# Prologue constant loads reordered with the identity first, gate-quarter schedule redistributed, unused semaphores and helpers removed

A Trainium2 kernel in raw Bass, reviewed for correctness before it was run.

## The reference

~~~python
import math
import jax, jax.numpy as jnp
from jax import lax
import numpy as np
D_MODEL = 1024
BATCH = 1
SEQ = 2048
DEPTH = 1
DEC_BATCH = 8
DEC_SEQ = 4
PAST_LEN = 8192
PAGE_SIZE = 128
N_META = 16
EPS = 1e-6
HEAD_DIM = 64
N_HEADS_A = D_MODEL // 2 // HEAD_DIM
N_KV_HEADS = N_HEADS_A // 4
GROUP = N_HEADS_A // N_KV_HEADS
WINDOW = 128
BLOCK = 128
ROPE_THETA = 10000.0
SWA_CACHE = min(WINDOW, PAST_LEN)
DK = 128
DV = 128
N_HEADS_B = D_MODEL // 2 // DV
CONV_W = 4
CHUNK = 64
D_FF = -(-8 * D_MODEL // (3 * 256)) * 256
Q_A = N_HEADS_A * HEAD_DIM
KV_A = N_KV_HEADS * HEAD_DIM
QK_B = N_HEADS_B * DK
V_B = N_HEADS_B * DV
CONV_DIM = 2 * QK_B + V_B
IN_SIZES = (Q_A, KV_A, KV_A, CONV_DIM, V_B, N_HEADS_B, N_HEADS_B, 2 * D_MODEL)
IN_DIM = sum(IN_SIZES)
kernel_name = 'hybrid_swa_sink_gated_deltanet_step'
def _rms_norm(x, w):
    xf = x.astype(jnp.float32)
    y = xf * lax.rsqrt(jnp.mean(xf * xf, axis=-1, keepdims=True) + EPS)
    return (y * w.astype(jnp.float32)).astype(x.dtype)
def _gated_rms_norm(o, z, w):
    of = o.astype(jnp.float32)
    y = of * lax.rsqrt(jnp.mean(of * of, axis=-1, keepdims=True) + EPS) * w.astype(jnp.float32)
    return (y * jax.nn.silu(z.astype(jnp.float32))).astype(z.dtype)
def _l2norm(x):
    return x * lax.rsqrt(jnp.sum(x * x, axis=-1, keepdims=True) + EPS)
def _rope(x, pos):
    half = HEAD_DIM // 2
    inv = ROPE_THETA ** (-jnp.arange(half, dtype=jnp.float32) / half)
    ang = pos.astype(jnp.float32)[:, None] * inv[None, :]
    cos = jnp.cos(ang)[None, :, None, :]
    sin = jnp.sin(ang)[None, :, None, :]
    xf = x.astype(jnp.float32)
    x1, x2 = xf[..., :half], xf[..., half:]
    return jnp.concatenate([x1 * cos - x2 * sin, x2 * cos + x1 * sin], axis=-1).astype(x.dtype)
def _sink_softmax(s, sinks, mask):
    sk = sinks.astype(jnp.float32).reshape(N_KV_HEADS, GROUP, 1, 1)
    s = jnp.where(mask, s, -jnp.inf)
    m = jnp.maximum(jnp.max(s, axis=-1, keepdims=True), sk)
    p = jnp.exp(s - m)
    return p / (jnp.sum(p, axis=-1, keepdims=True) + jnp.exp(sk - m))
def _swa_prompt(q, k, v, sinks):
    B, T = q.shape[:2]
    nb = -(-T // BLOCK)
    pad = ((0, 0), (0, nb * BLOCK - T), (0, 0), (0, 0))
    qb = jnp.pad(q, pad).reshape(B, nb, BLOCK, N_KV_HEADS, GROUP, HEAD_DIM)
    kb = jnp.pad(k, pad).reshape(B, nb, BLOCK, N_KV_HEADS, HEAD_DIM)
    vb = jnp.pad(v, pad).reshape(B, nb, BLOCK, N_KV_HEADS, HEAD_DIM)
    def band(x):
        prev = jnp.concatenate([jnp.zeros_like(x[:, :1]), x[:, :-1]], axis=1)
        return jnp.concatenate([prev, x], axis=2)
    kband, vband = band(kb), band(vb)
    qi = jnp.arange(BLOCK)[:, None]
    kj = jnp.arange(2 * BLOCK)[None, :]
    rel = qi + BLOCK - kj
    in_win = (rel >= 0) & (rel <= WINDOW)
    first = jnp.arange(nb)[:, None, None] == 0
    mask = in_win[None] & ~(first & (kj < BLOCK)[None])
    s = jnp.einsum('bnqkgd,bnskd->bnkgqs', qb, kband, preferred_element_type=jnp.float32) * (HEAD_DIM ** -0.5)
    p = _sink_softmax(s, sinks, mask[None, :, None, None])
    o = jnp.einsum('bnkgqs,bnskd->bnqkgd', p.astype(v.dtype), vband)
    return o.reshape(B, nb * BLOCK, Q_A)[:, :T]
def _swa_sample(q, k, v, k_past, v_past, sinks):
    B, L = q.shape[:2]
    kc = jnp.concatenate([k_past.astype(k.dtype), k], axis=1)
    vc = jnp.concatenate([v_past.astype(v.dtype), v], axis=1)
    qg = q.reshape(B, L, N_KV_HEADS, GROUP, HEAD_DIM)
    qi = jnp.arange(L)[:, None]
    kj = jnp.arange(SWA_CACHE + L)[None, :]
    rel = qi + SWA_CACHE - kj
    mask = (rel >= 0) & (rel <= WINDOW)
    s = jnp.einsum('bqkgd,bskd->bkgqs', qg, kc, preferred_element_type=jnp.float32) * (HEAD_DIM ** -0.5)
    p = _sink_softmax(s, sinks, mask)
    o = jnp.einsum('bkgqs,bskd->bqkgd', p.astype(v.dtype), vc).reshape(B, L, Q_A)
    return o, kc[:, -SWA_CACHE:], vc[:, -SWA_CACHE:]
def _short_conv(u, past, w):
    T = u.shape[1]
    up = jnp.concatenate([past.astype(u.dtype), u], axis=1)
    y = up[:, 0:T] * w[0]
    for i in range(1, CONV_W):
        y = y + up[:, i:i + T] * w[i]
    return jax.nn.silu(y), up[:, T:]
def _gated_delta_chunk(S, q, k, v, g, beta):
    L = q.shape[2]
    gc = jnp.cumsum(g, axis=-1)
    incl = jnp.tril(jnp.ones((L, L), dtype=bool))
    strict = jnp.tril(jnp.ones((L, L), dtype=bool), -1)
    diff = gc[..., :, None] - gc[..., None, :]
    decay = jnp.where(incl, jnp.exp(jnp.where(incl, diff, 0.0)), 0.0)
    kk = jnp.einsum('bhid,bhjd->bhij', k, k)
    a_mat = jnp.where(strict, beta[..., :, None] * decay * kk, 0.0) + jnp.eye(L, dtype=jnp.float32)
    eg = jnp.exp(gc)
    rhs = beta[..., None] * (v - eg[..., None] * jnp.einsum('bhid,bhde->bhie', k, S))
    u = lax.linalg.triangular_solve(a_mat, rhs, left_side=True, lower=True, unit_diagonal=True)
    qk = jnp.einsum('bhid,bhjd->bhij', q, k) * decay
    o = eg[..., None] * jnp.einsum('bhid,bhde->bhie', q, S) + jnp.einsum('bhij,bhje->bhie', qk, u)
    w_last = jnp.exp(gc[..., -1:] - gc)
    S_new = jnp.exp(gc[..., -1])[..., None, None] * S + jnp.einsum('bhjd,bhj,bhje->bhde', k, w_last, u)
    return S_new, o
def _delta_prompt(S0, q, k, v, g, beta):
    m = N_META
    S, o_meta = _gated_delta_chunk(S0, q[:, :, :m], k[:, :, :m], v[:, :, :m], g[:, :, :m], beta[:, :, :m])
    def to_chunks(x):
        x = x[:, :, m:]
        B, H, T = x.shape[:3]
        x = x.reshape((B, H, T // CHUNK, CHUNK) + x.shape[3:])
        return jnp.moveaxis(x, 2, 0)
    xs = (to_chunks(q), to_chunks(k), to_chunks(v), to_chunks(g), to_chunks(beta))
    S, o = lax.scan(lambda c, t: _gated_delta_chunk(c, *t), S, xs)
    o = jnp.moveaxis(o, 0, 2)
    o = o.reshape(o.shape[0], o.shape[1], -1, DV)
    return S, jnp.concatenate([o_meta, o], axis=2)
def _layer(h, pos, k_past, v_past, s0, conv_past, w, prompt):
    (norm_mix, w_in, conv_w, a_log, dt_bias, sinks, gdn_norm,
     w_oa, w_ob, w_out, norm_ffn, w_gate, w_up, w_down) = w
    B, T, _ = h.shape
    xn = _rms_norm(h, norm_mix)
    split_idx = np.cumsum(IN_SIZES)[:-1].tolist()
    qa, ka, va, qkv_b, z, a, b, gate_logits = jnp.split(xn @ w_in, split_idx, axis=-1)
    qa = _rope(qa.reshape(B, T, N_HEADS_A, HEAD_DIM), pos)
    ka = _rope(ka.reshape(B, T, N_KV_HEADS, HEAD_DIM), pos)
    va = va.reshape(B, T, N_KV_HEADS, HEAD_DIM)
    if prompt:
        oa = _swa_prompt(qa, ka, va, sinks)
        k_state, v_state = ka[:, -SWA_CACHE:], va[:, -SWA_CACHE:]
    else:
        oa, k_state, v_state = _swa_sample(qa, ka, va, k_past, v_past, sinks)
    cb, conv_state = _short_conv(qkv_b, conv_past, conv_w)
    qb, kb, vb = jnp.split(cb, [QK_B, 2 * QK_B], axis=-1)
    def heads(x, d):
        return jnp.swapaxes(x.reshape(B, T, N_HEADS_B, d), 1, 2).astype(jnp.float32)
    qb = _l2norm(heads(qb, DK)) * (DK ** -0.5)
    kb = _l2norm(heads(kb, DK))
    vb = heads(vb, DV)
    beta = jnp.swapaxes(jax.nn.sigmoid(b.astype(jnp.float32)), 1, 2)
    g = jnp.swapaxes(-jnp.exp(a_log.astype(jnp.float32))
                     * jax.nn.softplus(a.astype(jnp.float32) + dt_bias.astype(jnp.float32)), 1, 2)
    if prompt:
        s_new, ob = _delta_prompt(s0.astype(jnp.float32), qb, kb, vb, g, beta)
    else:
        s_new, ob = _gated_delta_chunk(s0.astype(jnp.float32), qb, kb, vb, g, beta)
    ob = jnp.swapaxes(ob, 1, 2).astype(h.dtype)
    ob = _gated_rms_norm(ob, z.reshape(B, T, N_HEADS_B, DV), gdn_norm).reshape(B, T, V_B)
    ga, gb = jnp.split(jax.nn.sigmoid(gate_logits), 2, axis=-1)
    h = h + (ga * (oa @ w_oa) + gb * (ob @ w_ob)) @ w_out
    hn = _rms_norm(h, norm_ffn)
    h = h + (jax.nn.silu(hn @ w_gate) * (hn @ w_up)) @ w_down
    return h, k_state, v_state, s_new.astype(h.dtype), conv_state
def setup_inputs(seed: int = 0) -> dict:
    key = jax.random.key(seed)
    ks = jax.random.split(key, 24)
    f32 = jnp.float32
    def nrm(k, shape, scale):
        return jax.random.normal(k, shape, f32) * scale
    dt = jnp.exp(jax.random.uniform(ks[11], (DEPTH, N_HEADS_B), f32, math.log(1e-3), math.log(1e-1)))
    return {
        'x_prompt': nrm(ks[0], (BATCH, SEQ, D_MODEL), 1.0),
        'x_sample': nrm(ks[1], (DEC_BATCH, DEC_SEQ, D_MODEL), 1.0),
        'cache_swa_k': nrm(ks[2], (DEPTH, DEC_BATCH, SWA_CACHE, N_KV_HEADS, HEAD_DIM), 1.0),
        'cache_swa_v': nrm(ks[3], (DEPTH, DEC_BATCH, SWA_CACHE, N_KV_HEADS, HEAD_DIM), 1.0),
        'state_delta': nrm(ks[4], (DEPTH, DEC_BATCH, N_HEADS_B, DK, DV), 0.1),
        'state_conv': nrm(ks[5], (DEPTH, DEC_BATCH, CONV_W - 1, CONV_DIM), 1.0),
        'meta_tokens': nrm(ks[6], (N_META, D_MODEL), 1.0),
        'norm_mix': 1.0 + nrm(ks[7], (DEPTH, D_MODEL), 0.02),
        'w_in': nrm(ks[8], (DEPTH, D_MODEL, IN_DIM), D_MODEL ** -0.5),
        'conv_w': nrm(ks[9], (DEPTH, CONV_W, CONV_DIM), CONV_W ** -0.5),
        'a_log': jnp.log(jax.random.uniform(ks[10], (DEPTH, N_HEADS_B), f32, 1.0, 16.0)),
        'dt_bias': dt + jnp.log(-jnp.expm1(-dt)),
        'sinks': nrm(ks[12], (DEPTH, N_HEADS_A), 0.5),
        'gdn_norm': 1.0 + nrm(ks[13], (DEPTH, DV), 0.02),
        'w_oa': nrm(ks[14], (DEPTH, Q_A, D_MODEL), Q_A ** -0.5),
        'w_ob': nrm(ks[15], (DEPTH, V_B, D_MODEL), V_B ** -0.5),
        'w_out': nrm(ks[16], (DEPTH, D_MODEL, D_MODEL), D_MODEL ** -0.5),
        'norm_ffn': 1.0 + nrm(ks[17], (DEPTH, D_MODEL), 0.02),
        'w_gate': nrm(ks[18], (DEPTH, D_MODEL, D_FF), D_MODEL ** -0.5),
        'w_up': nrm(ks[19], (DEPTH, D_MODEL, D_FF), D_MODEL ** -0.5),
        'w_down': nrm(ks[20], (DEPTH, D_FF, D_MODEL), D_FF ** -0.5),
        'norm_final': 1.0 + nrm(ks[21], (D_MODEL,), 0.02),
    }
def reference(x_prompt, x_sample, cache_swa_k, cache_swa_v, state_delta, state_conv,
              meta_tokens, norm_mix, w_in, conv_w, a_log, dt_bias, sinks, gdn_norm,
              w_oa, w_ob, w_out, norm_ffn, w_gate, w_up, w_down, norm_final):
    B = x_prompt.shape[0]
    meta = jnp.broadcast_to(meta_tokens.astype(x_prompt.dtype)[None], (B, N_META, D_MODEL))
    hp = jnp.concatenate([meta, x_prompt], axis=1)
    hs = x_sample
    pos_p = jnp.arange(hp.shape[1], dtype=jnp.int32)
    pos_s = PAST_LEN + jnp.arange(hs.shape[1], dtype=jnp.int32)
    kp_l, vp_l, sp_l, cp_l = [], [], [], []
    ks_l, vs_l, ss_l, cs_l = [], [], [], []
    for l in range(DEPTH):
        w = (norm_mix[l], w_in[l], conv_w[l], a_log[l], dt_bias[l], sinks[l], gdn_norm[l],
             w_oa[l], w_ob[l], w_out[l], norm_ffn[l], w_gate[l], w_up[l], w_down[l])
        s0_p = jnp.zeros((B, N_HEADS_B, DK, DV), jnp.float32)
        c0_p = jnp.zeros((B, CONV_W - 1, CONV_DIM), hp.dtype)
        hp, kp, vp, sp, cp = _layer(hp, pos_p, None, None, s0_p, c0_p, w, True)
        hs, kn, vn, sn, cn = _layer(hs, pos_s, cache_swa_k[l], cache_swa_v[l], state_delta[l], state_conv[l], w, False)
        kp_l.append(kp); vp_l.append(vp); sp_l.append(sp); cp_l.append(cp)
        ks_l.append(kn); vs_l.append(vn); ss_l.append(sn); cs_l.append(cn)
    y_prompt = _rms_norm(hp, norm_final)[:, N_META:]
    y_sample = _rms_norm(hs, norm_final)
    return (y_prompt, y_sample,
            jnp.stack(kp_l), jnp.stack(vp_l), jnp.stack(sp_l), jnp.stack(cp_l),
            jnp.stack(ks_l), jnp.stack(vs_l), jnp.stack(ss_l), jnp.stack(cs_l))
_drawn_inputs = setup_inputs
def setup_inputs(seed=0):
    import zlib
    import numpy as np
    out = dict(_drawn_inputs(seed))
    spreads = {}
    factors = {'sinks': 167.185, 'gdn_norm': 8.0, 'norm_ffn': 4.048, 'norm_final': 20.779}
    for name, (base, spread) in spreads.items():
        noise = np.random.default_rng([zlib.crc32(name.encode()), seed]).standard_normal(out[name].shape)
        drawn = base * np.exp(spread * noise) if base else spread * noise
        out[name] = __import__('jax').numpy.asarray(drawn.astype(out[name].dtype))
    for name, factor in factors.items():
        out[name] = (out[name] * factor).astype(out[name].dtype)
    return out
~~~

## The kernel before

This version passed the check below.

Parts that the change does not touch are left out, as marked.

~~~python
import numpy as np
import concourse.bass as bass
from concourse import mybir
F32, F32R = mybir.dt.float32, mybir.dt.float32r
ALU, ACT = mybir.AluOpType, mybir.ActivationFunctionType
AX = mybir.AxisListType
P = 128
DM, SEQ, DFF = 1024, 2048, 2816
NMETA, NB, NL = 16, 8, 4
NS = NMETA + NB * NL
NG, NT = 4, 4
GROWS = NT * P
W = NS + GROWS
KD = DM // P
HD, NHA, NKV, GQ = 64, 8, 2, 4
WIN = 128
NH = 4
CH = 64
KVAB = 2 * NKV * HD + 2 * NH
NCONV = 12
CW = 4
PAST = 8192
EPS = 1e-6
SCALE = HD ** -0.5
BIG = 1e30
FFC, FFK = 2, DFF // P // 2
LEVELS = (1, 2, 4, 8, 16, 32)
SLEVELS = (1, 2, 4, 8)
QUARTERS = (1, 2, 2, 0, 0, 1, 1, 1, 1, 1, 1, 0, 1, 1, 1, 1, 0, 1)
assert sum(QUARTERS) * NT == 64
IN_DELTA = dict(inputs=2, scores=(3, 8), exp=(5, 10), transposes=(6, 11), values=(7, 13))
IN_DELTA_S = dict(inputs=1, scores=(2, 6), exp=(3, 7), transposes=(4, 8), values=(5, 13))
SMALL_AT = 3
assert SMALL_AT + NHA < NCONV
IN_CONV = dict(inputs=4, scores=(5, 7), exp=(5, 7), transposes=(6, 8), values=(7, 9))
C_Q, C_CONV, C_Z, C_A, C_GATE = 0, 768, 2304, 2816, 2824
UNITS = ([("a1", i) for i in range(4)] + [("a2", i) for i in range(3)] + [("conv", j) for j in range(NCONV)]
         + [("gate", j) for j in range(16)] + [("z", j) for j in range(4)]
         + [(s, i) for i in range(4) for s in ("oa", "ob")]
         + [("out", i) for i in range(8)])
for _c in range(FFC):
    UNITS += [(s, _c * FFK + j) for j in range(FFK) for s in ("wg", "wu")]
    UNITS += [("down", _c * 12 + i) for i in range(12)]
UNIT_AT = {u: n for n, u in enumerate(UNITS)}
NU = len(UNITS)
RAW, HL, AHEAD = 2, 3, 2
PRE = 2
assert PRE == RAW == HL - 1 and NU % HL == 0 and NU % RAW == 1
CONST = {}
def const_columns():
    i = np.arange(P)[:, None]
    j = np.arange(P)[None, :]
    parts = [("ident", np.eye(P))]
    def chunked(tag, n, cid):
        same = cid[:, None] == cid[None, :]
        a, b = np.arange(n)[:, None], np.arange(n)[None, :]
# ... lines 57 to 84 left out
def rope_tables():
# ... lines 86 to 90 left out
    small = np.concatenate([rows(np.arange(NMETA)), rows(PAST + np.tile(np.arange(NL), NB))])
    main = rows(NMETA + np.arange(SEQ)).reshape(NG, NT, P, HD).transpose(0, 2, 1, 3)
    return np.ascontiguousarray(small), np.ascontiguousarray(main.reshape(NG, P, NT * HD))
PCOL = {}
# ... lines 95 to 97 left out
NPCOL = sum(w for _, w in PCOL.values())
def program(nc, d):
# ... lines 100 to 116 left out
    S = place("S", [P, NH, P])
# ... lines 118 to 188 left out
    o = r_c + (NT + 1) * DM * 4
    pre = [place(f"pre{s}", [P, CW - 1 + GROWS], F32, o + s * (GROWS + 8) * 4) for s in range(2)]; o += 2 * (GROWS + 8) * 4
    cy = [place(f"cy{s}", [P, W], F32, o + s * W * 4) for s in range(2)]; o += 2 * W * 4
    preM = [place(f"preM{s}", [P, CW - 1 + NMETA], F32, o + s * 96) for s in range(2)]; o += 192
    preS = [place(f"preS{s}", [P, NB, CW - 1 + NL], F32, o + s * 224) for s in range(2)]; o += 448
    sqc = place("sqc", [P, W], F32, o); o += W * 4
    assert o <= r_c + 2 * 8 * W * 4
    o = r_c
    q4 = {}
    for n in ("qn", "kn", "qe", "kb", "kw", "bv", "qT", "kTd", "qeT", "dA", "dT", "m0", "m1", "WT", "U0", "u"):
        q4[n] = place("d_" + n, [P, NH, P], F32, o); o += NH * P * 4
    X, Y, PT = (place(n, [P, NH, P], F32, r_c + i * NH * P * 4) for i, n in enumerate(("X", "Y", "PT")))
    kTS = place("kTS", [P, NS], F32, o)
    junk = place("junk", [P, P], F32, o + 512)
    qTt = place("qTt", [P, GQ, P], F32, o + 1024)
    qTs = place("qTs", [P, GQ, NS], F32, o + 1024)
    assert o + 1024 + GQ * P * 4 <= r_c + 2 * 8 * W * 4
    if at[0] > end:
        raise ValueError(f"SBUF is over by {at[0] - end}")
    bank = [nc.alloc_psum_tensor(f"bank{b}", [P, 512], F32) for b in range(8)]
    sems = {}
    def sem(name):
        if name not in sems:
            sems[name] = nc.alloc_semaphore(name)
        return sems[name]
    for n in range(RAW):
        sem(f"raw_in{n}")
    for n in """hi_done lo_done unit_started const_in x_in0 x_in1 x_in2 x_in3 x_inS rope_in conv_state_in hx_in hxS_in kv_out y_out end_out
        ahead_in0 ahead_in1 ahead_hi yS_out
        s_cache_in s_state_in s_mask_in v_meta_in nfin_in
        act_step dve_step pool_step pool_w pe_step
        sq_done rr_done xs_done xs_ps xh_done xl_done
        a_ps a_rd ab_rd beta_done rope_done
        conv_ps conv_rd conv_y conv_post tail_done zero_done
        attT_ps att_in sc_ps sc_done pexp_done pT_ps pT_rd0 pT_rd1 pv_ps oa_done e_done att_m
        nat_ps G_ps sq8_done rr8_done gsc_done arg_done dec_done scal_done natq_done
        bt_ps bt_rd kk_ps A_done QK_done X_done Y_ps Y_done m_done PT_ps PT_done D_ps DT_ps XY_done
        WU_ps WT_rd U_rd WS_ps u_done o_ps dS_ps S_done osq_done orr_done ob_done
        gate_ps gate_e gate_done
        z_ps z_silu obT_ps ob_lo oaT_ps oT_hi oT_lo prod_done
        mix_ps mixS_ps mix_rd mix_f mix_hi mix_lo state_out act_g dve_g gate_eS act_pre gsc_in ob_hi dve_S
        out_ps h_done
        ff_ps_g ff_ps_u sg_done hf_done hid_hi hid_lo down_ps h2_done
        sqc_done sum_ps gc_ps gc_in sums_in rs_done eg_done ysq_done yrr_done y_done S_start kwm_done masked_done""".split():
        sem(n)
    nums = sorted(s.num for s in sems.values())
    assert nums == list(range(nums[0], nums[-1] + 1))
    n_sems = len(sems)
    def c(name, n=None):
        a, w = CONST[name]
        return cm[:, a:a + (n or w)]
    def p(name, i=0, n=None):
        a, w = PCOL[name]
        return pr[:, a + i:a + i + (n or w - i)]
    def bc(ap, shape):
        return ap.unsqueeze(2).broadcast_to(shape)
    def bh(ap, shape):
        return ap.unsqueeze(1).broadcast_to(shape)
    def hd(ap, k=NH):
        return ap.rearrange("p (h e) -> p h e", h=k)
    n_of = lambda t: NS if t == "S" else P
    slot = lambda t: 0 if t == "S" else t + 1
    col = lambda t: 0 if t == "S" else NS + P * t
    NORM_A, NORM_B = (1, 3, 4), (5, 6, 7)
    def norm_square(act, t, k, src, junk_):
        n = n_of(t)
        act.activation(junk_[0:n, :], src, ACT.Square, accum_out=ss[0:n, k:k + 1]).then_inc(sem("sq_done"), 1)
    def norm_scale(dve, t, k, dst, src):
        n = n_of(t)
        dve.wait_ge(sem("rr_done"), k + 1)
        nc.vector.tensor_scalar(dst, src, rr[0:n, k:k + 1], None, ALU.mult).then_inc(sem("xs_done"), 1)
    def norm_transposes(pe, claim, t, k, q, src, banks):
        n = n_of(t)
        pe.wait_ge(sem("xs_done"), k + 1)
        for half in range(2):
            b = banks[(2 * q + half) % 3]
            claim(b, "xl_done", 4 * (2 * k + half + 1))
            for x in range(4):
                kk = 4 * half + x
                last = nc.tensor.transpose(bank[b][:, n * x:n * (x + 1)], src[0:n, P * kk:P * (kk + 1)], c("ident")[0:n, 0:n])
            last.then_inc(sem("xs_ps"), 1)
    def norm_hi(act, t, k, q, dst, w, banks):
        n = n_of(t)
        cs = slice(col(t), col(t) + n)
        for half in range(2):
            b = banks[(2 * q + half) % 3]
            act.wait_ge(sem("xs_ps"), 2 * k + half + 1)
            for x in range(4):
                kk = 4 * half + x
                act.activation(dst[0][:, kk, cs], bank[b][:, n * x:n * (x + 1)], ACT.Copy, scale=p(w, kk, 1)).then_inc(sem("xh_done"), 1)
    def norm_lo(dve, t, k, q, dst, w, banks):
        n = n_of(t)
        cs = slice(col(t), col(t) + n)
        for half in range(2):
            b = banks[(2 * q + half) % 3]
            dve.wait_ge(sem("xh_done"), 4 * (2 * k + half + 1))
            for x in range(4):
                kk = 4 * half + x
                nc.vector.scalar_tensor_tensor(dst[1][:, kk, cs], bank[b][:, n * x:n * (x + 1)], p(w, kk, 1),
                                               dst[0][:, kk, cs].bitcast(F32), ALU.mult, ALU.subtract).then_inc(sem("xl_done"), 1)
    def make_claim(pe):
        released = {}
# ... lines 291 to 295 left out
    def last_square(act, order):
        for q, t in enumerate(order):
            if q:
                act.wait_ge(sem("ysq_done"), q)
            n = n_of(t)
            act.activation(sqy[0:n, :], h[0:n, slot(t), :], ACT.Square, accum_out=ss[0:n, q:q + 1]).then_inc(sem("ysq_done"), 1)
    def last_root(pool, order):
        for q, t in enumerate(order):
            pool.wait_ge(sem("ysq_done"), q + 1)
            pool_root(pool, rr[0:n_of(t), q:q + 1], ss[0:n_of(t), q:q + 1], n_of(t), 1.0 / DM, 1).then_inc(sem("yrr_done"), 1)
    def last_scale(dve, order):
        dve.wait_ge(sem("nfin_in"), 16)
        for q, t in enumerate(order):
            n = n_of(t)
            dve.wait_ge(sem("yrr_done"), q + 1)
            nc.vector.scalar_tensor_tensor(yout[t][0:n, :], h[0:n, slot(t), :], rr[0:n, q:q + 1], nfin[0:n, :], ALU.mult,
                                           ALU.mult).then_inc(sem("y_done"), 1)
    pool_steps = [0]
    def pool_link(pool, ins):
        pool_steps[0] += 1
        ins.then_inc(sem("pool_step"), 1)
        pool.wait_ge(sem("pool_step"), pool_steps[0])
    def pool_root(pool, dst, src, n, mul, w):
        pool_link(pool, nc.gpsimd.tensor_scalar(dst, src, mul, EPS, ALU.mult, ALU.add))
        return nc.gpsimd.tensor_tensor(dst, dst, nhalf[0:n, 0:w], ALU.pow)
    def ahead_hi(act, n):
        act.wait_ge(sem(f"ahead_in{n}"), 16)
        act.copy(wh[n][:], raw[:, n, :]).then_inc(sem("ahead_hi"), 1)
    def ahead_lo(dve, n):
        dve.wait_ge(sem("ahead_hi"), n + 1)
        nc.vector.tensor_tensor(wl[n][:], raw[:, n, :], wh[n][:].bitcast(F32), ALU.subtract)
    def prologue():
        tiles = ["S"] + list(range(NT))
        with nc.Block() as block:
            @block.sync
            def _(sp):
                sp.dma_start(cm[:], d["consts"]).then_inc(sem("const_in"), 16)
                sp.dma_start(pr[:], d["params"]).then_inc(sem("const_in"), 16)
                sp.dma_start(xt0["S"][0:NMETA, :], d["meta_tokens"]).then_inc(sem("x_inS"), 16)
                sp.dma_start(xt0["S"][NMETA:NS, :], d["x_sample"]).then_inc(sem("x_inS"), 16)
                for t in range(NT):
                    sp.dma_start(xt0[t][:], d["x_prompt"][0, t]).then_inc(sem(f"x_in{t}"), 16)
                for n in range(PRE):
                    sp.dma_start(raw[:, n, :], d["wstream"][n]).then_inc(sem(f"ahead_in{n}"), 16)
            @block.tensor
            def _(pe):
                claim = make_claim(pe)
                pe.wait_ge(sem("const_in"), 32)
                for q, t in enumerate(tiles):
                    norm_transposes(pe, claim, t, q, q, xt0[t], NORM_B)
            @block.scalar
            def _(act):
                act.wait_ge(sem("const_in"), 32)
                act.activation(nal[:], p("alog"), ACT.Exp).then_inc(sem("act_step"), 1)
                for q, t in enumerate(tiles):
                    act.wait_ge(sem(f"x_in{t}"), 32 if t == "S" else 16)
                    if q:
                        act.wait_ge(sem("sq_done"), q)
                    norm_square(act, t, q, xt0[t][0:n_of(t), :], sqx0)
                    if q:
                        norm_hi(act, tiles[q - 1], q - 1, q - 1, xnT, "nmix", NORM_B)
                norm_hi(act, tiles[-1], NT, NT, xnT, "nmix", NORM_B)
                for n in range(PRE):
                    ahead_hi(act, n)
            @block.gpsimd
            def _(pool):
                pool_steps[0] = 0
                pool_link(pool, nc.gpsimd.memset(nhalf[:], -0.5))
                nc.gpsimd.memset(vn[:], 0.0)
                nc.gpsimd.memset(kT[:], 0.0)
                for q, t in enumerate(tiles):
                    n = n_of(t)
                    pool.wait_ge(sem("sq_done"), q + 1)
                    pool_root(pool, rr[0:n, q:q + 1], ss[0:n, q:q + 1], n, 1.0 / DM, 1).then_inc(sem("rr_done"), 1)
            @block.vector
            def _(dve):
                dve.wait_ge(sem("act_step"), 1)
                nc.vector.tensor_scalar(nal[:], nal[:], -1.0, None, ALU.mult)
                for q, t in enumerate(tiles):
                    norm_scale(dve, t, q, xt0[t][0:n_of(t), :], xt0[t][0:n_of(t), :])
# ... lines 376 to 380 left out
    def epilogue():
        with nc.Block() as block:
            @block.sync
            def _(sp):
                sp.dma_start(nfin[:], d["norm_final"]).then_inc(sem("nfin_in"), 16)
                sp.dma_start(d["dp_out"], S[:]).then_inc(sem("end_out"), 16)
                sp.dma_start(d["cp_out"], tail[:]).then_inc(sem("end_out"), 16)
                for t in range(NT):
                    sp.wait_ge(sem("y_done"), t + 1)
                    sp.dma_start(d["yp_out"][NG - 1, t], yout[t][:]).then_inc(sem("y_out"), 16)
                sp.wait_ge(sem("y_out"), 16 * NT)
                sp.wait_ge(sem("end_out"), 32)
            @block.scalar
            def _(act):
                last_square(act, range(NT))
            @block.gpsimd
            def _(pool):
                pool_steps[0] = 0
                last_root(pool, range(NT))
            @block.vector
            def _(dve):
                last_scale(dve, range(NT))
    def group(g, first):
        tiles = (["S"] if first else []) + list(range(NT))
        ix = {t: i for i, t in enumerate(tiles)}
        F = int(first)
        MAIN = slice(NS, W)
        SM = slice(0, NS)
        WA = W // 2 if first else GROWS
        CA = slice(W - WA, W)
        CB = slice(0, W - WA)
        live = slice(0, W) if first else MAIN
        tl = tiles[1:] + tiles[:1] if first else tiles
        nbs = [0, 1, 3, 4]
        LV = {t: (SLEVELS if t == "S" else LEVELS)[1:] for t in tiles}
        levels_before = lambda t: sum(len(LV[x]) for x in tiles[:ix[t]])
        spans = [(P, slice(1, NT + 1), "")] + ([(NS, slice(0, 1), "S")] if first else [])
        round_of = lambda t, gk: NHA * F + NKV * t + gk
        after = lambda t: 0 if t == "S" else t + 1 if t + 1 < NT else None
        B4K, B4G, B4S = 256, 384, 392
        with nc.Block() as block:
            @block.sync
            def _(sp):
                def weights(name, i):
                    while weights.n <= UNIT_AT[(name, i)]:
                        n = weights.n
                        if n >= PRE + RAW:
                            sp.wait_ge(sem("lo_done"), n - RAW - PRE + 1)
                        sp.dma_start(raw[:, n % RAW, :], d["wstream"][n]).then_inc(sem(f"raw_in{n % RAW}"), 16)
                        weights.n += 1
                weights.n = PRE
                weights("a1", 3)
                if first:
                    sp.dma_start(rope_t[0:NS, 0, :], d["rope_s"]).then_inc(sem("rope_in"), 16)
                    sp.dma_start(kcT[:], d["kcT"]).then_inc(sem("s_cache_in"), 16)
                    sp.dma_start(vc[:], d["vc"]).then_inc(sem("s_cache_in"), 16)
                    sp.dma_start(smask[:], d["smask"]).then_inc(sem("s_mask_in"), 16)
                    sp.dma_start(csin[:], d["csin"]).then_inc(sem("conv_state_in"), 16)
                    sp.dma_start(Sb[:], d["state_delta"]).then_inc(sem("s_state_in"), 16)
                sp.dma_start(rope_t[:, 1:, :], d["rope_m"][g].rearrange("p (t c) -> p t c", t=NT)).then_inc(sem("rope_in"), 16)
                if not first:
                    sp.dma_start(nfin[:], d["norm_final"]).then_inc(sem("nfin_in"), 16)
                    for t in range(NT):
                        weights("a2", max(t - 1, 0))
                        sp.wait_ge(sem("y_done"), t + 1)
                        sp.dma_start(d["yp_out"][g - 1, t], yout[t][:]).then_inc(sem("y_out"), 16)
                weights("conv", NCONV - 1)
                weights("gate", 3)
                if first:
                    sp.wait_ge(sem("tail_done"), NCONV)
                    sp.dma_start(d["cs_out"], csout[:]).then_inc(sem("kv_out"), 16)
                    sp.wait_ge(sem("a_rd"), 2 * len(tiles))
                    sp.dma_start(vn[P - NMETA:P, 1, :], qkv[0:NMETA, 0, 640:768]).then_inc(sem("v_meta_in"), 16)
                    sp.wait_ge(sem("rope_done"), 1)
                    for b in range(NB):
                        rows = slice(NMETA + NL * b, NMETA + NL * (b + 1))
                        sp.dma_start(d["ks_out"][b, WIN - NL:], qkv[rows, 0, 512:640]).then_inc(sem("kv_out"), 16)
                        sp.dma_start(d["vs_out"][b, WIN - NL:], qkv[rows, 0, 640:768]).then_inc(sem("kv_out"), 16)
                    sp.dma_start(d["ks_out"][:, 0:WIN - NL], d["kc"][:, NL:]).then_inc(sem("kv_out"), 16)
                    sp.dma_start(d["vs_out"][:, 0:WIN - NL], d["vcn"][:, NL:]).then_inc(sem("kv_out"), 16)
                    sp.wait_ge(sem("S_done"), 1)
                    sp.dma_start(d["ds_out"], Sb[:]).then_inc(sem("state_out"), 16)
                sp.wait_ge(sem("rope_done"), len(tiles))
                sp.dma_start(d["kp_out"], qkv[:, NT, 512:640]).then_inc(sem("kv_out"), 16)
                sp.dma_start(d["vp_out"], qkv[:, NT, 640:768]).then_inc(sem("kv_out"), 16)
                weights("out", 3)
                sp.wait_ge(sem("mix_rd"), 16)
                sp.dma_start(h[:, 1:, :], d["x_prompt"][g].rearrange("t p n -> p t n")).then_inc(sem("hx_in"), 16)
                if first:
                    sp.dma_start(h[0:NMETA, 0, :], d["meta_tokens"]).then_inc(sem("hxS_in"), 16)
                    sp.dma_start(h[NMETA:NS, 0, :], d["x_sample"]).then_inc(sem("hxS_in"), 16)
                weights("wu", 1)
                weights("down", 13)
                sp.wait_ge(sem("unit_started"), UNIT_AT[("down", 12)] + 1)
                for t in range(NT):
                    sp.dma_start(xt[t][:], d["x_prompt"][g + 1, t]).then_inc(sem(f"x_in{t}"), 16)
                    weights("down", 14 + t)
                if first:
                    sp.dma_start(nfin[:], d["norm_final"]).then_inc(sem("nfin_in"), 16)
                weights("down", 23)
                for n in (1, 0):
                    sp.wait_ge(sem("lo_done"), NU - PRE - n)
                    sp.dma_start(raw[:, n, :], d["wstream"][n]).then_inc(sem(f"ahead_in{n}"), 16)
                if first:
                    sp.wait_ge(sem("y_done"), 1)
                    sp.dma_start(d["ys_out"], yout["S"][NMETA:NS, :]).then_inc(sem("yS_out"), 16)
                    sp.wait_ge(sem("yS_out"), 16)
                else:
                    sp.wait_ge(sem("y_out"), 16 * NT)
                sp.wait_ge(sem("kv_out"), 16 * (2 + (2 * NB + 3 if first else 0)))
            @block.tensor
            def _(pe):
                claim = make_claim(pe)
                def unit(name, i):
                    n = UNIT_AT[(name, i)]
                    if n >= PRE:
                        pe.wait_ge(sem("lo_done"), n - PRE + 1)
                    state = [False]
                    def mm(*a, **k):
                        ins = nc.tensor.matmul(*a, **k)
                        if not state[0]:
                            ins.then_inc(sem("unit_started"), 1)
                            state[0] = True
                        return ins
# ... lines 505 to 706 left out
                def delta(t):
# ... lines 708 to 737 left out
                    for q, l in enumerate(LV[t]):
# ... lines 739 to 743 left out
                        M = q4[f"m{q % 2}"]
# ... lines 745 to 1225 left out
            def _(dve):
# ... lines 1227 to 1420 left out
                def delta_out(t):
                    i, n = ix[t], n_of(t)
                    dve.wait_ge(sem("orr_done"), i + 1)
                    dst = obS[:] if t == "S" else post[:, 0:NH, col(t):col(t) + P]
                    v_.tensor_tensor(dst, bank[5][0:n, :].rearrange("p (h e) -> p h e", h=NH), bc(rr[0:n, 8:12], [n, NH, P]), ALU.mult).then_inc(sem("ob_done"), 1)
                def delta(t):
                    i, n, s = ix[t], n_of(t), slot(t)
                    tag = "S" if t == "S" else ""
                    bt = beta[0:n, s, :]
                    dve.wait_ge(sem("G_ps"), i + 1)
                    if i:
                        dve.wait_ge(sem("S_done"), F + 2 * t)
                    row = bank[4][:, 0:NH * n].rearrange("p (h n) -> p h n", h=NH)
                    if t == "S":
                        step(v_.tensor_copy(egl[:, :, 0:1], row[:, :, NMETA - 1:NMETA]))
                        step(v_.tensor_copy(egl[:, :, 1:1 + NB], row[:, :, NMETA + NL - 1::NL]))
                    else:
                        step(v_.tensor_copy(egl[:, :, 0:2], row[:, :, CH - 1::CH]))
                    v_.tensor_tensor(q4["dA"][0:n, :, 0:n], row[0:n], bh(c("negA" + tag)[0:n, 0:n], [n, NH, n]), ALU.add).then_inc(sem("arg_done"), 1)
                    v_.tensor_tensor(q4["dT"][0:n, :, 0:n], row[0:n], bh(c("negT" + tag)[0:n, 0:n], [n, NH, n]), ALU.subtract).then_inc(sem("arg_done"), 1)
                    settle()
                    if i:
                        delta_out(tiles[i - 1])
                    beside(t, 0)
                    dve.wait_ge(sem("dec_done"), 9 * i + 5)
                    dve.wait_ge(sem("kk_ps"), 2 * i + 1)
                    for x in range(NH):
                        ins = v_.scalar_tensor_tensor(q4["dA"][0:n, x, 0:n], bank[1][0:n, n * x:n * (x + 1)], bt[:, x:x + 1],
                                                      q4["dA"][0:n, x, 0:n], ALU.mult, ALU.mult)
                        if x < NH - 1:
                            step(ins)
                    ins.then_inc(sem("A_done"), 1)
                    dve.wait_ge(sem("A_done"), i + 1)
                    settle()
                    dve.wait_ge(sem("bt_ps"), 3 * i + 2)
                    link(v_.tensor_tensor(X[0:n, :, 0:n], q4["dA"][0:n, :, 0:n], bh(c("lm1")[0:n, 0:n], [n, NH, n]), ALU.mult))
                    v_.tensor_tensor(X[0:n, :, 0:n], bh(c("ident")[0:n, 0:n], [n, NH, n]), X[0:n, :, 0:n], ALU.subtract).then_inc(sem("X_done"), 1)
                    dve.wait_ge(sem("kk_ps"), 2 * i + 2)
                    dve.wait_ge(sem("dec_done"), 9 * i + 9)
                    v_.tensor_tensor(q4["dT"][0:n, :, 0:n], bank[2][0:n, 0:NH * n].rearrange("p (h n) -> p h n", h=NH),
                                     q4["dT"][0:n, :, 0:n], ALU.mult).then_inc(sem("QK_done"), 1)
                    dve.wait_ge(sem("nat_ps"), 3 * i + 3)
                    scaled(t, ("kb", "kw", "bv"))
                    beside(t, 1)
                    beside(t, 2)
                    dve.wait_ge(sem("X_done"), i + 1)
                    lb = levels_before(t)
                    for q, l in enumerate(LV[t]):
                        beside(t, 3 + 2 * q)
                        dve.wait_ge(sem("DT_ps"), lb + q + 1)
                        if l != LV[t][-1]:
                            dve.wait_ge(sem("D_ps"), lb - i + q + 1)
                            step(v_.tensor_tensor(X[0:n, :, 0:n], X[0:n, :, 0:n], bank[6][0:n, 0:NH * n].rearrange("p (h n) -> p h n", h=NH), ALU.subtract))
                        dve.wait_ge(sem("Y_done"), i + 1)
                        v_.tensor_tensor(Y[0:n, :, 0:n], Y[0:n, :, 0:n], bank[3][0:n, 0:NH * n].rearrange("p (h n) -> p h n", h=NH), ALU.subtract).then_inc(sem("XY_done"), 1)
                        dve.wait_ge(sem("XY_done"), lb + q + 1)
                        settle()
                        beside(t, 4 + 2 * q)
                    beside(t, 13)
                    U0, u = q4["U0"], q4["u"]
                    if t == "S":
                        step(v_.memset(WTm[:], 0.0))
                        step(v_.memset(qeTm[:], 0.0))
                        settle()
                        dve.wait_ge(sem("WT_rd"), 1)
                        dve.wait_ge(sem("bt_rd"), 3)
                        for b in range(NB):
                            cs = slice(NMETA + NL * b, NMETA + NL * (b + 1))
                            step(v_.tensor_copy(WTm[:, :, b, cs], q4["WT"][:, :, cs]))
                            ins = v_.tensor_copy(qeTm[:, :, b, cs], q4["qeT"][:, :, cs])
                            if b < NB - 1:
                                step(ins)
                        ins.then_inc(sem("masked_done"), 1)
                        settle()
                        dve.wait_ge(sem("U_rd"), 1)
                        dve.wait_ge(sem("WS_ps"), 1)
                        v_.tensor_tensor(u[0:NS], U0[0:NS], bank[1][0:NS, :].rearrange("p (h e) -> p h e", h=NH), ALU.subtract).then_inc(sem("u_done"), 1)
                        delta_rows(0)
                        dve.wait_ge(sem("dec_done"), 1)
                        for b in range(NB + 1):
                            dve.wait_ge(sem("dS_ps"), b + 1)
                            src = bank[(3, 1)[b % 2]][:].rearrange("p (h e) -> p h e", h=NH)
                            if b == 0:
                                v_.tensor_copy(S[:], src).then_inc(sem("dve_S"), 1)
                            else:
                                for x in range(NH):
                                    ins = v_.scalar_tensor_tensor(Sb[:, b - 1, x, :], Sb[:, b - 1, x, :], egl[:, x, b:b + 1], src[:, x, :], ALU.mult, ALU.add)
                                    if x < NH - 1:
                                        step(ins)
                                ins.then_inc(sem("dve_S"), 1)
                        settle()
                        dve.wait_ge(sem("dve_S"), NB + 1)
                        v_.tensor_copy(st[:, 63:64], egl[:, 0, 0:1]).then_inc(sem("S_done"), 1)
                    else:
                        dve.wait_ge(sem("U_rd"), i + 1)
                        if t == 0 and not first:
                            step(v_.memset(st[:, 3:4], 0.0))
                        for k in range(P // CH):
                            e = 2 * t + k
                            rs = slice(CH * k, CH * (k + 1))
                            dve.wait_ge(sem("WS_ps"), F + e + 1)
                            v_.tensor_tensor(u[rs], U0[rs], bank[1][rs, :].rearrange("p (h e) -> p h e", h=NH), ALU.subtract).then_inc(sem("u_done"), 1)
                            if k == 1 and t + 1 < NT:
                                delta_rows(t + 1)
                            beside(t, 14 + 2 * k)
                            dve.wait_ge(sem("dS_ps"), (NB + 1) * F + e + 1)
                            dve.wait_ge(sem("o_ps"), F + e + 1)
                            for x in range(NH):
                                ins = v_.scalar_tensor_tensor(S[:, x, :], S[:, x, :], egl[:, x, k:k + 1], bank[3][:, P * x:P * (x + 1)], ALU.mult, ALU.add)
                                if x < NH - 1:
                                    step(ins)
                            ins.then_inc(sem("S_done"), 1)
                            settle()
                            dve.wait_ge(sem("S_done"), F + e + 1)
                            beside(t, 15 + 2 * k)
                delta_rows(tiles[0])
                for t in tiles:
                    delta(t)
                delta_out(NT - 1)
                settle()
                for j in range(NH):
                    lo_until("z", j)
                    dve.wait_ge(sem("oT_hi"), (1 + F) * (j + 1))
                    if first:
                        v_.tensor_tensor(oT[1][:, j, SM], bank[5][:, 0:NS], oT[0][:, j, SM].bitcast(F32), ALU.subtract).then_inc(sem("oT_lo"), 1)
                    v_.tensor_tensor(oT[1][:, j, MAIN], bank[(6, 7)[j % 2]][:], oT[0][:, j, MAIN].bitcast(F32), ALU.subtract).then_inc(sem("oT_lo"), 1)
                    dve.wait_ge(sem("z_silu"), j + 1)
                    dve.wait_ge(sem("obT_ps"), (1 + F) * (j + 1))
                    if j >= 1:
                        dve.wait_ge(sem("ob_hi"), j)
                        dve.wait_ge(sem("ob_lo"), j)
                    if first:
                        step(v_.scalar_tensor_tensor(prod[:, SM], bank[5][:, 0:NS], p("gdn"), sz[:, SM], ALU.mult, ALU.mult))
                    v_.scalar_tensor_tensor(prod[:, MAIN], bank[3 + j % 2][:], p("gdn"), sz[:, MAIN], ALU.mult, ALU.mult).then_inc(sem("prod_done"), 1)
                    dve.wait_ge(sem("ob_hi"), j + 1)
                    settle()
                    v_.tensor_tensor(oT[1][:, NH + j, live], prod[:, live], oT[0][:, NH + j, live].bitcast(F32), ALU.subtract).then_inc(sem("ob_lo"), 1)
                for i in range(4):
                    lo_until("oa", i)
                    lo_until("ob", i)
                    for x in range(2):
                        j = 2 * i + x
                        dve.wait_ge(sem("mix_ps"), 4 * i + 3 + x)
                        dve.wait_ge(sem("gate_done"), 2 * j + 2)
                        if first:
                            dve.wait_ge(sem("mixS_ps"), 4 * i + 3 + x)
                            step(v_.tensor_tensor(mixt[0][:, CB], bank[(2, 5)[x]][:, 0:WA], gate[:, j, CB], ALU.mult))
                            step(v_.tensor_tensor(mixt[1][:, CB], bank[(6, 7)[x]][:, 0:WA], gate[:, 8 + j, CB], ALU.mult))
                        v_.tensor_tensor(mixt[0][:, CA], bank[(0, 3)[x]][:, 0:WA], gate[:, j, CA], ALU.mult).then_inc(sem("mix_rd"), 1)
                        v_.tensor_tensor(mixt[1][:, CA], bank[(1, 4)[x]][:, 0:WA], gate[:, 8 + j, CA], ALU.mult).then_inc(sem("mix_rd"), 1)
                        dve.wait_ge(sem("mix_rd"), 2 * j + 2)
                        settle()
                        v_.tensor_tensor(mixt[2][:, live], mixt[0][:, live], mixt[1][:, live], ALU.add).then_inc(sem("mix_f"), 1)
                        dve.wait_ge(sem("mix_hi"), j + 1)
                        v_.tensor_tensor(mixT[1][:, j, live], mixt[2][:, live], mixT[0][:, j, live].bitcast(F32), ALU.subtract).then_inc(sem("mix_lo"), 1)
                def add_rows(ps, done, base_n, banks, c2):
                    for q, t in enumerate(tl):
# ... lines 1578 to 1582 left out
                for c2 in range(2):
                    for u in range(4):
                        lo_until("out", 4 * c2 + u)
                    if c2 == 0:
                        dve.wait_ge(sem("hx_in"), 16)
                        if first:
                            dve.wait_ge(sem("hxS_in"), 32)
                    add_rows("out_ps", "h_done", len(tl) * c2, ([0, 1, 3, 4], [5, 6, 7, 0])[c2], c2)
                for q, t in enumerate(tl):
                    n = n_of(t)
                    if q >= 2:
                        dve.wait_ge(sem("xs_ps"), 2 * (q - 1))
                    norm_scale(dve, t, q, hs[q % 2][0:n, :], h[0:n, slot(t), :])
                    if q >= 1:
                        norm_lo(dve, tl[q - 1], q - 1, q - 1, hnT, "nffn", NORM_A)
                norm_lo(dve, tl[-1], len(tl) - 1, len(tl) - 1, hnT, "nffn", NORM_A)
                dve.wait_ge(sem("kv_out"), 16 * (2 + (2 * NB + 3 if first else 0)))
                for cc in range(FFC):
                    for jj in range(FFK):
                        j = cc * FFK + jj
                        lo_until("wg", j)
                        lo_until("wu", j)
                        dve.wait_ge(sem("sg_done"), j + 1)
                        dve.wait_ge(sem("ff_ps_u"), (1 + F) * (j + 1))
                        if j >= 2:
                            dve.wait_ge(sem("hid_hi"), j - 1)
# ... lines 1609 to 1643 left out
def kernel(**inputs):
# ... lines 1645 to 1649 left out
    def load(name, x):
        x = np.ascontiguousarray(x)
        arrays["in_" + name] = x
        d[name] = nc.dram_tensor("in_" + name, x.shape, mybir.dt.from_np(x.dtype), kind="ExternalInput").ap()
    def store(name, shape):
        d[name] = nc.dram_tensor("out_" + name, shape, F32, kind="ExternalOutput").ap()
# ... lines 1656 to 1725 left out
~~~

## The change

The prologue should begin its norms and transposes sooner. The small parameter table, the first tokens and the 128 identity columns are loaded first, and the remaining constant columns go to the end of the load queue. The tensor engine waits only for the identity, and the scalar engine only for the parameters. The gate matmul quarters are also spread differently over the delta steps, and semaphores, helpers and a scratch memset with no remaining use are dropped.

~~~diff
--- before.py
+++ after.py
@@ -25,9 +25,9 @@
 BIG = 1e30
 FFC, FFK = 2, DFF // P // 2
 LEVELS = (1, 2, 4, 8, 16, 32)
 SLEVELS = (1, 2, 4, 8)
-QUARTERS = (1, 2, 2, 0, 0, 1, 1, 1, 1, 1, 1, 0, 1, 1, 1, 1, 0, 1)
+QUARTERS = (1, 2, 1, 1, 2, 1, 1, 1, 0, 0, 1, 0, 1, 0, 1, 1, 1, 1)
 assert sum(QUARTERS) * NT == 64
 IN_DELTA = dict(inputs=2, scores=(3, 8), exp=(5, 10), transposes=(6, 11), values=(7, 13))
 IN_DELTA_S = dict(inputs=1, scores=(2, 6), exp=(3, 7), transposes=(4, 8), values=(5, 13))
 SMALL_AT = 3
@@ -212,25 +212,18 @@
             sems[name] = nc.alloc_semaphore(name)
         return sems[name]
     for n in range(RAW):
         sem(f"raw_in{n}")
-    for n in """hi_done lo_done unit_started const_in x_in0 x_in1 x_in2 x_in3 x_inS rope_in conv_state_in hx_in hxS_in kv_out y_out end_out
-        ahead_in0 ahead_in1 ahead_hi yS_out
-        s_cache_in s_state_in s_mask_in v_meta_in nfin_in
-        act_step dve_step pool_step pool_w pe_step
-        sq_done rr_done xs_done xs_ps xh_done xl_done
-        a_ps a_rd ab_rd beta_done rope_done
-        conv_ps conv_rd conv_y conv_post tail_done zero_done
-        attT_ps att_in sc_ps sc_done pexp_done pT_ps pT_rd0 pT_rd1 pv_ps oa_done e_done att_m
-        nat_ps G_ps sq8_done rr8_done gsc_done arg_done dec_done scal_done natq_done
-        bt_ps bt_rd kk_ps A_done QK_done X_done Y_ps Y_done m_done PT_ps PT_done D_ps DT_ps XY_done
-        WU_ps WT_rd U_rd WS_ps u_done o_ps dS_ps S_done osq_done orr_done ob_done
-        gate_ps gate_e gate_done
-        z_ps z_silu obT_ps ob_lo oaT_ps oT_hi oT_lo prod_done
-        mix_ps mixS_ps mix_rd mix_f mix_hi mix_lo state_out act_g dve_g gate_eS act_pre gsc_in ob_hi dve_S
-        out_ps h_done
-        ff_ps_g ff_ps_u sg_done hf_done hid_hi hid_lo down_ps h2_done
-        sqc_done sum_ps gc_ps gc_in sums_in rs_done eg_done ysq_done yrr_done y_done S_start kwm_done masked_done""".split():
+    for n in """hi_done lo_done unit_started const_in ident_in x_in0 x_in1 x_in2 x_in3 x_inS rope_in conv_state_in hx_in hxS_in
+        kv_out y_out end_out ahead_in0 ahead_in1 ahead_hi yS_out s_cache_in s_state_in s_mask_in v_meta_in
+        nfin_in act_step dve_step pool_step sq_done rr_done xs_done xs_ps xh_done xl_done a_ps a_rd ab_rd
+        beta_done rope_done conv_ps conv_rd conv_y conv_post tail_done attT_ps att_in sc_ps sc_done pexp_done
+        pT_ps pT_rd0 pT_rd1 pv_ps oa_done e_done att_m nat_ps G_ps arg_done dec_done natq_done bt_ps bt_rd kk_ps
+        A_done QK_done X_done Y_ps Y_done m_done PT_ps PT_done D_ps DT_ps XY_done WU_ps WT_rd U_rd WS_ps u_done
+        o_ps dS_ps S_done osq_done orr_done ob_done gate_ps gate_e gate_done z_ps z_silu obT_ps ob_lo oaT_ps
+        oT_hi oT_lo prod_done mix_ps mixS_ps mix_rd mix_f mix_hi mix_lo state_out act_g dve_g gate_eS act_pre
+        ob_hi dve_S out_ps h_done ff_ps_g ff_ps_u sg_done hf_done hid_hi hid_lo down_ps h2_done sqc_done sum_ps
+        gc_ps gc_in sums_in rs_done eg_done ysq_done yrr_done y_done kwm_done masked_done""".split():
         sem(n)
     nums = sorted(s.num for s in sems.values())
     assert nums == list(range(nums[0], nums[-1] + 1))
     n_sems = len(sems)
@@ -243,10 +236,8 @@
     def bc(ap, shape):
         return ap.unsqueeze(2).broadcast_to(shape)
     def bh(ap, shape):
         return ap.unsqueeze(1).broadcast_to(shape)
-    def hd(ap, k=NH):
-        return ap.rearrange("p (h e) -> p h e", h=k)
     n_of = lambda t: NS if t == "S" else P
     slot = lambda t: 0 if t == "S" else t + 1
     col = lambda t: 0 if t == "S" else NS + P * t
     NORM_A, NORM_B = (1, 3, 4), (5, 6, 7)
@@ -328,25 +319,27 @@
         tiles = ["S"] + list(range(NT))
         with nc.Block() as block:
             @block.sync
             def _(sp):
-                sp.dma_start(cm[:], d["consts"]).then_inc(sem("const_in"), 16)
                 sp.dma_start(pr[:], d["params"]).then_inc(sem("const_in"), 16)
                 sp.dma_start(xt0["S"][0:NMETA, :], d["meta_tokens"]).then_inc(sem("x_inS"), 16)
                 sp.dma_start(xt0["S"][NMETA:NS, :], d["x_sample"]).then_inc(sem("x_inS"), 16)
+                sp.dma_start(cm[:, 0:P], d["consts"][:, 0:P]).then_inc(sem("ident_in"), 16)
                 for t in range(NT):
                     sp.dma_start(xt0[t][:], d["x_prompt"][0, t]).then_inc(sem(f"x_in{t}"), 16)
                 for n in range(PRE):
                     sp.dma_start(raw[:, n, :], d["wstream"][n]).then_inc(sem(f"ahead_in{n}"), 16)
+                sp.dma_start(cm[:, P:], d["consts"][:, P:]).then_inc(sem("const_in"), 16)
+                sp.wait_ge(sem("const_in"), 32)
             @block.tensor
             def _(pe):
                 claim = make_claim(pe)
-                pe.wait_ge(sem("const_in"), 32)
+                pe.wait_ge(sem("ident_in"), 16)
                 for q, t in enumerate(tiles):
                     norm_transposes(pe, claim, t, q, q, xt0[t], NORM_B)
             @block.scalar
             def _(act):
-                act.wait_ge(sem("const_in"), 32)
+                act.wait_ge(sem("const_in"), 16)
                 act.activation(nal[:], p("alog"), ACT.Exp).then_inc(sem("act_step"), 1)
                 for q, t in enumerate(tiles):
                     act.wait_ge(sem(f"x_in{t}"), 32 if t == "S" else 16)
                     if q:
@@ -416,9 +409,9 @@
         levels_before = lambda t: sum(len(LV[x]) for x in tiles[:ix[t]])
         spans = [(P, slice(1, NT + 1), "")] + ([(NS, slice(0, 1), "S")] if first else [])
         round_of = lambda t, gk: NHA * F + NKV * t + gk
         after = lambda t: 0 if t == "S" else t + 1 if t + 1 < NT else None
-        B4K, B4G, B4S = 256, 384, 392
+        B4K, B4S = 256, 392
         with nc.Block() as block:
             @block.sync
             def _(sp):
                 def weights(name, i):
@@ -1512,10 +1505,8 @@
                         dve.wait_ge(sem("dve_S"), NB + 1)
                         v_.tensor_copy(st[:, 63:64], egl[:, 0, 0:1]).then_inc(sem("S_done"), 1)
                     else:
                         dve.wait_ge(sem("U_rd"), i + 1)
-                        if t == 0 and not first:
-                            step(v_.memset(st[:, 3:4], 0.0))
                         for k in range(P // CH):
                             e = 2 * t + k
                             rs = slice(CH * k, CH * (k + 1))
                             dve.wait_ge(sem("WS_ps"), F + e + 1)
~~~

## The check

The check is the build for the chip, then a run in the instruction-level simulator with its race detector on. The run must end, and the outputs must be finite and agree with the reference within bounds. The ways it can end:

A. it passes
B. a data race: two accesses to the same memory (SBUF, PSUM or DRAM) that nothing orders, a PSUM bank conflict among them
C. a semaphore race: a wait that different increments can meet, or an increment or clear that is not ordered with a wait and can change what the wait sees
D. deadlock or hang: instructions wait on each other for ever, whether the build finds the cycle, the simulator stops, or the run times out
E. NaN or inf turns up in an output or on the way
F. wrong values: finite, but they differ from the reference by more than the check allows
G. a read of memory that was never written or still holds another tile's data, or an access out of bounds
H. the build refuses the kernel: no space, an operand or instruction that the hardware rules do not allow, or a check of the builder such as low-precision accumulation
I. the chip stops the program with an error

## The review, before the run

**Prologue constants (highest risk).** Before the change, `const_in` received 16 from `cm` and 16 from `pr`, and both PE and ACT waited for 32. That total can be met only when both loads have landed.

Now `const_in` is raised by `sp.dma_start(pr[:], d["params"])` and, nine DMAs later, by `sp.dma_start(cm[:, P:], d["consts"][:, P:])`. ACT waits with `act.wait_ge(sem("const_in"), 16)`. SP executes no wait between the two starts, and its `sp.wait_ge(sem("const_in"), 32)` comes after the second. Nothing ACT does holds back the second start either.

Both transfers can therefore be in flight while ACT waits for half of the total. The Trainium skill's page "DMA: Bandwidth & Descriptors" says one queue does not complete in FIFO order. It also says two DMAs sharing a semaphore can fill a count before the first has landed. For example, 10 increments from `params` and 6 from the constants make 16.

ACT then reads `p("alog")`, and later `p("nmix")` through `norm_hi`. DVE's `norm_lo` also reads `pr`, ordered only through ACT. The intended event, "`pr` has landed", is not what the wait proves. Queue distance makes the bad order unlikely, but it does not order the increments.

The rest of the visible kernel avoids this pattern:
- `x_in0` to `x_in3`, `ahead_in0` and `ahead_in1` give each load its own semaphore.
- `x_inS`, `end_out`, `y_out` and `kv_out` are waited on at their full totals.
- `raw_in` is reused only behind a `lo_done` wait.

A separate semaphore for the second load, or for `params`, would close it.

**Identity.** `const_columns` places `ident` first with width 128, so `cm[:, 0:P]` is exactly that block. `ident_in` has one increment of 16 and one wait for 16. The two `cm` writes cover disjoint columns. Safe.

**Other constants.** The visible prologue reads only `ident` from `cm`. SP's wait for 32 keeps the prologue block from ending before the remaining columns have landed, so later blocks find them loaded.

**x loads and norms.** The `x_inS` total is still 32. ACT's wait, `sq_done`, `rr_done`, `xs_done`, `xs_ps`, `xh_done` and `xl_done` keep their counts. `norm_transposes` still waits on `xs_done` before it reads `xt0`. Bank rotation over `NORM_B` is unchanged.

**QUARTERS.** The new entries sum to 16, so the assertion gives 64, and there are still 18 positions. Running totals are 1, 3, 4, 5, 7, 8, 9, 10, 10, 10, 11, 11, 12, 12, 13, 14, 15, 16. Each main tile still finishes four gate units, so SP's `weights("gate", 3)` before the `S_done` wait still covers tile 0. The consumers are not shown. A different interleave with attention work could expose a bank or ordering problem. However, the old table also spread quarters across the whole step, and the totals differ by at most two at any position.

**Removed semaphores.** Comparing the lists, nine names disappear: `pool_w`, `pe_step`, `zero_done`, `sq8_done`, `rr8_done`, `gsc_done`, `scal_done`, `gsc_in` and `S_start`. `ident_in` is added. No shown line uses a removed name. The same holds for `hd` and `B4G`. A hidden use of either would be a name error at build.

**Removed memset.** The memset wrote `st[:, 3:4]` only in non-first groups at tile 0, and no shown line reads it. Its `step` leaves together with its increment, so `settle` should stay balanced. The S updates keep their own steps and the `S_done` wait.

**Numerics and space.** No arithmetic, shape, dtype or allocation changes, except which columns each DMA carries.

**Least trusted place:** the ACT wait for 16 on `const_in`, which two unordered DMAs raise.

Chances: A 19%, B 5%, C 68%, D 3%, E 1%, F 1%, G 1%, H 2%, I 0%.

Forecast: C.

## The result

The version failed with a semaphore race.

~~~text
SemaphoreRace: SP (I-183) increments semaphore 105:const_in from 16 to 32 and is not ordered after Activation (I-243)'s wait for it >= 16, which can be met by SP (I-173) (incremented it to 16) and also by this update: on hardware the wait may pass after either.
~~~

## The repair

A later version passed the same check. Against the failing version:

~~~diff
--- before.py
+++ after.py
@@ -207,19 +207,19 @@
         raise ValueError(f"SBUF is over by {at[0] - end}")
     bank = [nc.alloc_psum_tensor(f"bank{b}", [P, 512], F32) for b in range(8)]
     sems = {}
     def sem(name):
         if name not in sems:
             sems[name] = nc.alloc_semaphore(name)
         return sems[name]
     for n in range(RAW):
         sem(f"raw_in{n}")
-    for n in """hi_done lo_done unit_started const_in ident_in x_in0 x_in1 x_in2 x_in3 x_inS rope_in conv_state_in hx_in hxS_in
+    for n in """hi_done lo_done unit_started const_in param_in ident_in x_in0 x_in1 x_in2 x_in3 x_inS rope_in conv_state_in hx_in hxS_in
         kv_out y_out end_out ahead_in0 ahead_in1 ahead_hi yS_out s_cache_in s_state_in s_mask_in v_meta_in
         nfin_in act_step dve_step pool_step sq_done rr_done xs_done xs_ps xh_done xl_done a_ps a_rd ab_rd
         beta_done rope_done conv_ps conv_rd conv_y conv_post tail_done attT_ps att_in sc_ps sc_done pexp_done
         pT_ps pT_rd0 pT_rd1 pv_ps oa_done e_done att_m nat_ps G_ps arg_done dec_done natq_done bt_ps bt_rd kk_ps
         A_done QK_done X_done Y_ps Y_done m_done PT_ps PT_done D_ps DT_ps XY_done WU_ps WT_rd U_rd WS_ps u_done
         o_ps dS_ps S_done osq_done orr_done ob_done gate_ps gate_e gate_done z_ps z_silu obT_ps ob_lo oaT_ps
         oT_hi oT_lo prod_done mix_ps mixS_ps mix_rd mix_f mix_hi mix_lo state_out act_g dve_g gate_eS act_pre
         ob_hi dve_S out_ps h_done ff_ps_g ff_ps_u sg_done hf_done hid_hi hid_lo down_ps h2_done sqc_done sum_ps
         gc_ps gc_in sums_in rs_done eg_done ysq_done yrr_done y_done kwm_done masked_done""".split():
@@ -314,37 +314,37 @@
         act.copy(wh[n][:], raw[:, n, :]).then_inc(sem("ahead_hi"), 1)
     def ahead_lo(dve, n):
         dve.wait_ge(sem("ahead_hi"), n + 1)
         nc.vector.tensor_tensor(wl[n][:], raw[:, n, :], wh[n][:].bitcast(F32), ALU.subtract)
     def prologue():
         tiles = ["S"] + list(range(NT))
         with nc.Block() as block:
             @block.sync
             def _(sp):
-                sp.dma_start(pr[:], d["params"]).then_inc(sem("const_in"), 16)
+                sp.dma_start(pr[:], d["params"]).then_inc(sem("param_in"), 16)
                 sp.dma_start(xt0["S"][0:NMETA, :], d["meta_tokens"]).then_inc(sem("x_inS"), 16)
                 sp.dma_start(xt0["S"][NMETA:NS, :], d["x_sample"]).then_inc(sem("x_inS"), 16)
                 sp.dma_start(cm[:, 0:P], d["consts"][:, 0:P]).then_inc(sem("ident_in"), 16)
                 for t in range(NT):
                     sp.dma_start(xt0[t][:], d["x_prompt"][0, t]).then_inc(sem(f"x_in{t}"), 16)
                 for n in range(PRE):
                     sp.dma_start(raw[:, n, :], d["wstream"][n]).then_inc(sem(f"ahead_in{n}"), 16)
                 sp.dma_start(cm[:, P:], d["consts"][:, P:]).then_inc(sem("const_in"), 16)
-                sp.wait_ge(sem("const_in"), 32)
+                sp.wait_ge(sem("const_in"), 16)
             @block.tensor
             def _(pe):
                 claim = make_claim(pe)
                 pe.wait_ge(sem("ident_in"), 16)
                 for q, t in enumerate(tiles):
                     norm_transposes(pe, claim, t, q, q, xt0[t], NORM_B)
             @block.scalar
             def _(act):
-                act.wait_ge(sem("const_in"), 16)
+                act.wait_ge(sem("param_in"), 16)
                 act.activation(nal[:], p("alog"), ACT.Exp).then_inc(sem("act_step"), 1)
                 for q, t in enumerate(tiles):
                     act.wait_ge(sem(f"x_in{t}"), 32 if t == "S" else 16)
                     if q:
                         act.wait_ge(sem("sq_done"), q)
                     norm_square(act, t, q, xt0[t][0:n_of(t), :], sqx0)
                     if q:
                         norm_hi(act, tiles[q - 1], q - 1, q - 1, xnT, "nmix", NORM_B)
                 norm_hi(act, tiles[-1], NT, NT, xnT, "nmix", NORM_B)
~~~

## Which parts matter

Each of these was run through the same check:

- the repair without its part at lines 341 to 341 (from `act.wait_ge(sem("const_in"), 16)`) of the failing version: passed the check
- only the part of the repair at lines 323 to 323 (from `sp.dma_start(pr[:], d["params"]).then_inc(sem("const_in"), 16)`) of the failing version: was refused by the build ("AssertionError:  /   line 1706, in kernel: program(nc, d) /   line 1629, in program: assert len(sems) == n_sems")
- only the part of the repair at lines 341 to 341 (from `act.wait_ge(sem("const_in"), 16)`) of the failing version: was refused by the build ("AssertionError:  /   line 1706, in kernel: program(nc, d) /   line 1629, in program: assert len(sems) == n_sems")
- the repair without its part at lines 216 to 216 (from `for n in """hi_done lo_done unit_started const_in ident_in x_in0 x_in1`) of the failing version: was refused by the build ("AssertionError:  /   line 1706, in kernel: program(nc, d) /   line 1629, in program: assert len(sems) == n_sems")
- the repair without its part at lines 323 to 323 (from `sp.dma_start(pr[:], d["params"]).then_inc(sem("const_in"), 16)`) of the failing version: failed with a semaphore race ("SemaphoreRace: SP (I-406) waits for semaphore $105 const_in >= 16, which can be met by SP (I-173) (incremented it to 16) and also by SP (I-183) (incremented it to 32): on hardware the wait may pass after either.")
- the repair without its part at lines 332 to 332 (from `sp.wait_ge(sem("const_in"), 32)`) of the failing version: deadlocked ("DeadlockException: Deadlock detected! / simulate(): machine quiescent with 5 timeline(s) still parked — deadlock: /   core 0 I-406: parked on SemWait { wait: SyncWait { sync_type: semaphore, id: 105, ant_name: Some("const_in"), wait_mode: sem_ge_imm, wait_value: Some(32), wait_reg: None }, receive_overhead_ns: 0 }")

## Why

**The fault.** Two DMAs raise `const_in`, and one waiter stops at half their total. SP's prologue begins with `sp.dma_start(pr[:], d["params"]).then_inc(sem("const_in"), 16)`. Nine other loads follow, then `sp.dma_start(cm[:, P:], d["consts"][:, P:]).then_inc(sem("const_in"), 16)`. ACT opens with `act.wait_ge(sem("const_in"), 16)`.

In the version before the change, PE and ACT waited for 32, the full total, so the order of the increments did not matter. A wait for 16 takes on the meaning "`pr` has landed", which this shared counter cannot prove.

**The message.** SP (I-173) takes the semaphore to 16 and SP (I-183) takes it from 16 to 32. The difference of ten in the instruction numbers matches the last `cm` load being the tenth start after the `pr` load.

SP has no wait between those starts, so nothing ACT does holds back the second one. Its increment is therefore not ordered after ACT's wait, and either update can meet the wait. SP's own `sp.wait_ge(sem("const_in"), 32)` asks for the full total and is not the line the checker names.

**The repair.** The `pr` load gets its own `param_in`, which leaves one increment of 16 on each semaphore. The runs of parts separate the lines:

- The load line is the cure. Without it the race remains, now at SP's lowered wait: two loads still raise `const_in`, and I-406 asks for 16.
- The name in the list is required. Without it the build stops at `assert len(sems) == n_sems`, because `sem("param_in")` is created late. The two runs of a single part fail there for the same reason.
- The SP wait must fall to 16 because `const_in` now totals 16. In the run without that part, the code order is the last `cm` load, which gives the only 16, then the wait for 32. The waiter is SP at I-406, with wait value 32. No instruction holds it; the second increment simply no longer exists.
- ACT's move to `param_in` is not needed to pass. Without it ACT waits for `const_in` at 16, which then has a single source.

The full repair cures the fault rather than quieting the check: ACT waits for the whole count of the very load it reads. It also keeps the early start. In the variant without ACT's move, ACT waits for the last load in the queue, and nothing waits on `param_in`, since the repair uses that name nowhere else.

The new `QUARTERS`, the dropped semaphores and helpers, the dropped `memset` and the `ident_in` load stay unchanged in the version that passed. They have nothing to do with this failure.

**Not settled.** No run shows why the variant without ACT's move raises no data race on `pr`. The DMA page offers a possible reading: each semaphore write lands after every earlier write of its SDMA engine, so a later load on all 16 engines would cover an earlier one. Whether the checker reasons this way is not shown. Ordering SP's second `const_in` load behind ACT's wait, for instance through `act_step`, was not run.

## On a chip

It could do harm, though the bad order looks unlikely. The Trainium skill's page "DMA: Bandwidth & Descriptors" says a semaphore shared by two DMAs in flight can reach its count through early engines of the second, and reports stale partitions seen on trn2; here ACT could read `p("alog")` before every engine's share of `pr` had landed. Some engines would have to run ten loads ahead of others, and no chip run is shown.

## The review in hindsight

The review was right in letter and cause. The deciding step was to count the sources of `const_in`, compare 16 with the total of 32, and then ask whether anything ACT does holds back the second start: "SP executes no wait between the two starts". The example of 10 plus 6 increments gave the mechanism, and the proposed separate semaphore is what the repair uses.

It also correctly cleared SP's wait for 32, the identity load, the removed names and, with a reservation, the quarter table; all of those that the repair left alone are in the version that passed.

One small slip: it calls the second load "nine DMAs later". Nine loads lie between the two, so it is the tenth start after, as I-173 and I-183 agree. Nothing depends on that.

## What to carry to other kernels

When a wait for several loads is lowered so that one engine can start earlier, list every increment of that semaphore that may be in flight at the wait. If a later one is not held back by the waiter, the lower count need not name a particular load, even when that load was issued first on the same queue. Give the early load its own semaphore, then adjust the remaining waits to the new totals: here, leaving the old 32 in place deadlocked.
